# A change to a kernel

A Trainium2 kernel in raw Bass. Each change is traced through the code before it is run; then its result is given, and at the end why.

## The inputs

From the reference program:

~~~python
D_MODEL = 2048
BATCH = 1
SEQ = 256
DEPTH = 1
MLA_HEADS = 16
MLA_Q_RANK = 512
MLA_KV_RANK = 512
MLA_NOPE = 128
MLA_ROPE = 64
MLA_V = 128
MLA_QK_DIM = MLA_NOPE + MLA_ROPE
ROPE_THETA = 10000.0
FOX_HEADS = 16
FOX_HEAD_DIM = 128
FOX_FORGET_BIAS = 2.0
MLA_WIDTH = MLA_HEADS * MLA_V
FOX_WIDTH = FOX_HEADS * FOX_HEAD_DIM
MIX_WIDTH = MLA_WIDTH + FOX_WIDTH
Q_BLOCK = 128
PEER_HEADS = 8
PEER_QUERY_DIM = 256
PEER_HALF = PEER_QUERY_DIM // 2
PEER_N_KEYS = 128
PEER_N_EXPERTS = PEER_N_KEYS * PEER_N_KEYS
PEER_TOPK = 16
PEER_BLOCK = 128
NORM_EPS = 1e-6
IN_SPLIT_SIZES = (MLA_Q_RANK, MLA_KV_RANK, MLA_ROPE,
                  FOX_WIDTH, FOX_WIDTH, FOX_WIDTH, FOX_HEADS,
                  MLA_WIDTH, FOX_WIDTH)
IN_WIDTH = sum(IN_SPLIT_SIZES)
IN_SPLIT_POINTS = tuple(sum(IN_SPLIT_SIZES[:i + 1]) for i in range(len(IN_SPLIT_SIZES) - 1))
DEPTH_2 = 2
D_MIX = D_MODEL
A_HEADS = 4
A_HEAD_DIM = 128
A_QK_HALF = A_HEAD_DIM // 2
D_A = A_HEADS * A_HEAD_DIM
def setup_inputs(seed=0):
    out = dict(first_inputs(seed))
    for name, value in second_inputs(seed + 1).items():
        if name != "x":
            out[name + "_2"] = value
    return out
def setup_inputs(seed=0):
    import zlib
    import numpy as np
    out = dict(_drawn_inputs(seed))
    spreads = {}
    factors = {'mix_norm_g': 3.51,
     'b_gate': 6.904,
     'mla_q_latent_g': 7.251,
     'mla_kv_latent_g': 6.288,
     'mla_q_norm_g': 7.778,
     'mla_k_norm_g': 7.678,
     'fox_q_norm_g': 5.106,
     'fox_k_norm_g': 5.751,
     'diff_lambda_2': 6.771,
     'diff_head_gain_2': 30.409,
     'conv_b_2': 8.0,
     'conv_ln_g_2': 31.742,
     'conv_ln_b_2': 28.775}
    for name, (base, spread) in spreads.items():
        noise = np.random.default_rng([zlib.crc32(name.encode()), seed]).standard_normal(out[name].shape)
        drawn = base * np.exp(spread * noise) if base else spread * noise
        out[name] = __import__('jax').numpy.asarray(drawn.astype(out[name].dtype))
    for name, factor in factors.items():
        out[name] = (out[name] * factor).astype(out[name].dtype)
    return out
~~~

## The kernel

This version passes the check below. Parts that the changes do not touch are left out, as marked.

~~~python
import math
from contextlib import ExitStack
import numpy as np
import concourse.bass as bass
from concourse import mybir
F32 = mybir.dt.float32
U32 = mybir.dt.uint32
I32 = mybir.dt.int32
ALU = mybir.AluOpType
ACT = mybir.ActivationFunctionType
AX = mybir.AxisListType.X
P = 128
S = 256
# ... lines 14 to 28 left out
TAPS = 31
CC = 4
# ... lines 31 to 33 left out
COLS = [("qlat_g", 4), ("kvlat_g", 4), ("mq_g", 1), ("mk_g", 1), ("fq_g", 1), ("fk_g", 1),
        ("conv_w", 2 * CC * TAPS), ("conv_b", 2 * CC), ("cln_g", 2 * CC), ("cln_b", 2 * CC), ("head_g", 2),
# ... lines 36 to 41 left out
KONST = [("ident", P), ("mix_g", DC), ("ones", P), ("tri", P), ("aid", P), ("mask", S), ("iota", TOPK), ("eps6", 1), ("eps5", 1),
         ("lsc128", 1), ("lsc192", 1), ("one", 1)]
KOL = {}
NKONST = 0
for _name, _n in KONST:
    KOL[_name] = NKONST
    NKONST += _n
GROUPS = ["fox", "mla"] * 4
KINDS2 = ["diff", "dil", "dil"]
EMIX = [[0, 0, 4, 5, 0], [10, 6, 6, 6, 0]]
# ... lines 52 to 58 stand in the diff
    return list(range(NB - 1)) + ([NB - 1] if n >= 15 else []) + ([NB] if 24 <= n < 228 or n >= 256 else [])
BUF = []
for _n in range(2 * TT * SLOTS):
    BUF.append(min(allowed(_n), key=lambda b: max([m for m in range(_n) if BUF[m] == b], default=b - NB - 1)))
PREV = [max([m for m in range(n) if BUF[m] == BUF[n]], default=None) for n in range(2 * TT * SLOTS)]
ARRIVALS = [BUF[:n + 1].count(BUF[n]) for n in range(2 * TT * SLOTS)]
# ... lines 65 to 103 left out
class Count:
    def __init__(self, eng, sem):
        self.eng, self.sem, self.n = eng, sem, 0
    def add(self, ins):
        ins.then_inc(self.sem, 1)
        self.n += 1
    def own(self, back=0):
        self.eng.wait_ge(self.sem, self.n - back)
    def link(self, ins):
        self.add(ins)
        self.own()
def build(nc, a, out):
    with ExitStack() as ctx:
        def sb(name, shape, dt=F32):
            return ctx.enter_context(nc.sbuf_tensor(name, shape, dt))
        def sem(name):
            return ctx.enter_context(nc.semaphore(name))
# ... lines 121 to 127 left out
        hT = sb("hT", [P, DC, P])
# ... lines 129 to 138 left out
        psO = ctx.enter_context(nc.psum_tensor("psO", [P, 4, 512], F32))
        psX = ctx.enter_context(nc.psum_tensor("psX", [P, 2, 512], F32))
        psP = ctx.enter_context(nc.psum_tensor("psP", [P, 2, 512], F32))
        ident = kst[:, KOL["ident"]:KOL["ident"] + P]
# ... lines 143 to 150 left out
        def col(name, i=0):
            if name == "mix_g":
                return kst[:, KOL[name] + i:KOL[name] + i + 1]
            return cols[:, COL[name] + i:COL[name] + i + 1]
# ... lines 155 to 192 left out
        lat = [mN, mT_raw]
        S1 = wk(7424, 8448)
        u_n, glu_n = S1[:, 0:512], S1[:, 512:1024]
        convh = v3(wk(8448, 9080), P + TAPS - 1)
        cacc, csq = v3(wk(9080, 9592), P), v3(wk(3328, 3840), P)
# ... lines 198 to 203 stand in the diff
        mkr = v3(kv[:, 8192:9216], P)
        akc = [v3(kv[:, 3072 * l:3072 * l + 512], P) for l in range(LAYERS2)]
        avc = [kv[:, 3072 * l + 512:3072 * l + 1024] for l in range(LAYERS2)]
        bkc = [v3(kv[:, 3072 * l + 1024:3072 * l + 2048], P) for l in range(LAYERS2)]
        bvc = [kv[:, 3072 * l + 2048:3072 * l + 3072] for l in range(LAYERS2)]
# ... lines 209 to 220 left out
            return rows[:, b, :] if b < NB else hrow[:, 1 - n // (2 * SLOTS), :]
        bgrow = rows[:, 0:2, :].rearrange("p a d -> p (a d)")
        names = ["unit_used", "proj_ready", "bank_done", "x_in", "x_left_in", "x1_in", "in_in", "first_in", "booted", "gain_done", "gain_taken", "chunk_taken", "act_own", "dve_own", "pool_own",
                 "k_in", "h_norm", "xt_done", "xt_act", "xt_dve", "rope_arg", "rope_sin", "lam_dot", "lam_exp", "lat_scaled", "latT_done",
                 "latq_ready", "latk_ready", "f_abs", "f_log", "logf_ready", "f_done", "f_ready", "rhsF_ready", "rs_ready", "qk_ready",
# ... lines 226 to 232 stand in the diff
        (unit_used, proj_ready, bank_done, x_in, x_left_in, x1_in, in_in, first_in, booted, gain_done, gain_taken, chunk_taken, act_own, dve_own, pool_own,
         k_in, h_norm, xt_done, xt_act, xt_dve, rope_arg, rope_sin, lam_dot, lam_exp, lat_scaled, latT_done,
         latq_ready, latk_ready, f_abs, f_log, logf_ready, f_done, f_ready, rhsF_ready, rs_ready, qk_ready,
# ... lines 236 to 242 stand in the diff
        row_in = [sem(f"row_in{b}") for b in range(NB + 1)]
        N_IN = 4
        block = ctx.enter_context(nc.Block())
        def nk(t):
            return P * (t + 1)
# ... lines 248 to 271 left out
            return [old] if t == 0 else [old, v1]
        @block.vector
        def _(dve):
            V = nc.vector
            own = Count(dve, dve_own)
# ... lines 277 to 283 stand in the diff
                k, b = s % SLOTS, BUF[n]
                dve.wait_ge(row_in[b], 16 * ARRIVALS[n])
                if s < SLOTS:
                    V.tensor_tensor_reduce(out=row_buf(n), in0=row_buf(n), in1=hrow[:, t, :], scale=1.0, scalar=0.0,
                                           op0=ALU.mult, op1=ALU.add, accum_out=dots[t][:, k:k + 1]).then_inc(row_used, 1)
                else:
                    if s == SLOTS:
                        dve.wait_ge(gelu_done, t + 1)
                        link(V.tensor_tensor(dots[t], dots[t], gates[t], ALU.mult))
                    else:
                        dve.wait_ge(row_used, n)
# ... lines 295 to 327 stand in the diff
                        own.add(V.transpose(dst[b_:b_ + 32, :, a_:a_ + 32], src[a_:a_ + 32, :, b_:b_ + 32]))
                own.own()
            def take_xT(split, how, which=range(4)):
                for r in which:
                    seen["xt"] += 1
# ... lines 333 to 335 left out
                    if how == "copy":
                        ins = V.tensor_copy(hT[:, 4 * r:4 * r + 4, :], v3(psX[:, r % 2, :], P))
                    for j in range(4):
                        c, src = 4 * r + j, psX[:, r % 2, P * j:P * (j + 1)]
                        if how in ("mix_g", "ffn_g"):
                            ins = V.tensor_scalar(hT[:, c, :], src, col(how, c), None, ALU.mult)
                        elif how == "ln":
                            ins = V.tensor_scalar(hT[:, c, :], src, col("ln_g", c), col("ln_b", c), ALU.mult, ALU.add)
                    ins.then_inc(xt_dve, 1)
# ... lines 345 to 382 left out
            def startup_end():
# ... lines 384 to 387 left out
                for l in range(LAYERS2):
# ... lines 389 to 391 left out
                    link(V.tensor_scalar(headg[:, l:l + 1], col("head_g", l), 1.0 - lam_init, None, ALU.mult))
# ... lines 393 to 422 left out
            def take_kT(kind, t, i, l):
# ... lines 424 to 427 left out
                (V.tensor_scalar(dst, src, col(gain), None, ALU.mult) if gain else V.tensor_copy(dst, src)).then_inc(kT_ready, 1)
# ... lines 429 to 440 left out
            def add_out(t, alpha, between=None, step=0.02):
                for d in range(4):
                    if between is not None:
# ... lines 444 to 447 left out
                    if alpha is None:
                        V.tensor_tensor(xv, xv, psO[:, d, :], ALU.add).then_inc(x_added, 1)
                        continue
                    sum_ = msum[:, d:d + 1]
                    if t == 1:
                        link(V.tensor_tensor_reduce(out=xv, in0=xv, in1=psO[:, d, :], scale=1.0, scalar=0.0, op0=ALU.add, op1=ALU.add,
                                                    accum_out=sum_))
                        dve.sem_inc(x_added, 1)
                    else:
                        if alpha == 0.0:
                            link(V.tensor_copy(xv, psO[:, d, :]))
                        else:
                            link(V.scalar_tensor_tensor(out=xv, in0=xv, scalar=alpha, in1=psO[:, d, :], op0=ALU.mult, op1=ALU.add))
# ... lines 461 to 483 left out
            def layer1(t, split):
# ... lines 485 to 505 left out
                for g in range(N1):
# ... lines 507 to 509 left out
                    if g == 0:
                        dve.wait_ge(latT_done, t + 1)
                        for c in range(LC):
                            ins = V.tensor_scalar(ckvT[:, c, :], psX[:, 1, P * c:P * (c + 1)], col("kvlat_g", c), None, ALU.mult)
                        ins.then_inc(latk_ready, 1)
# ... lines 515 to 541 left out
                    if turned(t, g):
# ... lines 543 to 546 left out
                        V.tensor_scalar(kT, kT, col("fk_g" if kind == "fox" else "mk_g"), None, ALU.mult).then_inc(kT_ready, 1)
# ... lines 548 to 556 left out
                    elif kind == "fox":
                        n = nk(t)
                        V.scalar_tensor_tensor(out=v3(rhsF[:, 0:HG * n], n), in0=over(FT[:, 0:n], HG), scalar=-1.0,
                                               in1=rep(ident[0:16, 4 * i:4 * i + 4], n), op0=ALU.mult, op1=ALU.mult).then_inc(rhsF_ready, 1)
# ... lines 561 to 596 left out
            def experts(t, split):
# ... lines 598 to 615 left out
                for d in range(4):
# ... lines 617 to 619 left out
                    own.add(V.scalar_tensor_tensor(out=hrow[:, t, w], in0=x_sb[:, t, w], scalar=rsh[:, t:t + 1],
                                                   in1=psO[:, d, :] if t else grow[:, w], op0=ALU.mult, op1=ALU.mult))
# ... lines 622 to 626 left out
                for i in range(4):
# ... lines 628 to 630 left out
                    link(V.tensor_copy(sc, v3(psO[:, i, :], NK)))
# ... lines 632 to 651 left out
                    dve.sem_inc(ids_ready, 1)
# ... lines 653 to 659 left out
                dve.wait_ge(top_exp, t + 1)
# ... lines 661 to 663 left out
            def finish_rows(t):
                assert peer["n"] == 2 * SLOTS * (t + 1)
                dve.wait_ge(row_used, 2 * SLOTS * (t + 1))
                dve.sem_inc(x_final, 1)
# ... lines 668 to 683 left out
            def layer2(l, t, split):
# ... lines 685 to 691 left out
                if r == 3:
                    add_out(0, 0.0)
                    layer_end(1, 0, 2)
                    link(V.tensor_scalar(x_sb[:, 1, :], x_sb[:, 1, :], ALPHA, None, ALU.mult))
                    dve.wait_ge(bias_in, 64)
                    add_mask(slice(0, P), lnc_far)
                if r == 4:
                    link(V.scalar_tensor_tensor(out=x_sb[:, 1, :], in0=x_sb[:, 1, :], scalar=ALPHA, in1=ln_g0, op0=ALU.mult, op1=ALU.mult))
                    link(V.scalar_tensor_tensor(out=x_sb[:, 1, :], in0=ln_b0, scalar=ALPHA, in1=x_sb[:, 1, :], op0=ALU.mult, op1=ALU.add))
# ... lines 701 to 706 stand in the diff
                    if t == 1:
                        dve.wait_ge(chunk_taken, CH["b", l, t, "q", g] + 1)
                        turn(qT, v3(q_raw, P))
                        dve.sem_inc(qT_ready, 1)
                    if g:
# ... lines 712 to 716 left out
                            take_y(CH["b", l, t, "gate", g - 1])
                        if t == 1:
                            turn(mT, v3(mN, P))
                            if g == 1:
                                link(V.tensor_scalar(mT_raw, mT_raw, headg[:, l:l + 1], None, ALU.mult))
# ... lines 722 to 729 stand in the diff
                            dve.sem_inc(csum_ready, 1)
                        dve.wait_ge(cm_done, r)
                        link(V.tensor_scalar(cmean, psX[:, 1, 0:P], 1.0 / 512, None, ALU.mult))
                        link(V.tensor_tensor(cacc, cacc, over(cmean, CC), ALU.subtract))
                        dve.sem_inc(cc_ready, 1)
                        if t == 1:
                            dve.wait_ge(csq_ready, r)
                            link(V.tensor_reduce(cmean, csq.rearrange("p c s -> p s c"), AX, ALU.add))
                            dve.sem_inc(csum_ready, 1)
# ... lines 739 to 741 left out
                        link(V.tensor_tensor(cacc, cacc, over(crs, CC), ALU.mult))
                        for c in range(CC):
                            own.add(V.tensor_scalar(cacc[:, c, :], cacc[:, c, :], col("cln_g", l * CC + c), col("cln_b", l * CC + c),
                                                    ALU.mult, ALU.add))
                        own.own()
                        dve.sem_inc(cn_ready, 1)
                    if t == 0 and l == 0 and g == 0:
                        mix(0.15)
# ... lines 750 to 761 stand in the diff
                    if t == 1 and kind != "diff":
                        turn_P(t)
                    if kind == "diff":
                        mix(early[3])
                        softmax_in(kind, t, i, S1, 1)
# ... lines 767 to 843 left out
        def _(pool):
            own = Count(pool, pool_own)
            T = nc.gpsimd.tensor_tensor
            def gather(n):
                t, s = divmod(n, 2 * SLOTS)
                k, b = s % SLOTS, BUF[n]
                if s < SLOTS and s % 32 == 0:
                    pool.wait_ge(ids_ready, 4 * t + s // 32 + 1)
                if n == 15:
                    pool.wait_ge(ids_ready, 4)
                if BUF[n] == NB and NB not in BUF[:n]:
                    pool.wait_ge(xt_done, 12)
                if PREV[n] is not None:
                    pool.wait_ge(row_used, PREV[n] + 1)
                pool.indirect_dma_start(out=row_buf(n), out_offset=None, in_=a["peer_u" if s < SLOTS else "peer_v"],
                                        in_offset=bass.IndirectOffsetOnAxis(ap=eid[t][:, k:k + 1], axis=0)).then_inc(row_in[b], 16)
            def conv(l, t, step):
                k, second = divmod(step, 2)
                w4 = cols[:, COL["conv_w"] + l * CC * TAPS:COL["conv_w"] + (l + 1) * CC * TAPS].rearrange("p (c k) -> p c k", k=TAPS)
                bias4 = cols[:, COL["conv_b"] + l * CC:COL["conv_b"] + (l + 1) * CC]
                wk_ = w4[:, :, k:k + 1].to_broadcast([P, CC, P])
                moved = convh[:, :, k:k + P]
                if step == 0:
                    pool.wait_ge(h_in, 2 * t + l + 1)
                    head = convh[:, :, 0:TAPS - 1]
                    own.link(nc.gpsimd.tensor_copy(head, hist[l]))
                if not second:
                    own.link(T(cacc if k == 0 else csq, moved, wk_, ALU.mult))
                elif k == 0:
                    own.link(T(cacc, cacc, rep(bias4, P), ALU.add))
                else:
                    own.link(T(cacc, cacc, csq, ALU.add))
                if step == 2 * TAPS - 1:
                    pool.sem_inc(conv_done, 1)
# ... lines 878 to 884 left out
            for l in range(LAYERS2):
                for step in range(2 * TAPS):
                    conv(l, 1, step)
# ... lines 888 to 901 left out
        def _(sp):
            sp.dma_start(x_sb[:, 0, 0:D // 2], a["x"][:, 0, 0:D // 2]).then_inc(x_left_in, 16)
            sp.dma_start(x_sb[:, 0, D // 2:D], a["x"][:, 0, D // 2:D]).then_inc(x_in, 16)
            for u, (p, row, n, how, count) in enumerate(STREAM):
                if (p, row) == (("b", 0, 1), 0):
                    sp.wait_ge(row_used, 4 * SLOTS - 4)
# ... lines 908 to 921 left out
        def _(act):
# ... lines 923 to 928 left out
            def rsqrt_(dst, src, scale, eps, bias=None):
                own.link(A(dst, src, ACT.Ln, bias=eps, scale=scale))
                return A(dst, dst, ACT.Exp, scale=-0.5, **({} if bias is None else {"bias": kc(bias)}))
            def norm_x(t):
# ... lines 933 to 938 left out
                else:
                    for d in range(4):
                        w = slice(512 * d, 512 * (d + 1))
                        A(hrow[:, t, w], x_sb[:, t, w], ACT.Copy, scale=rsx[:, t:t + 1]).then_inc(h_norm, 1)
            def take_xT(split, how, which=range(4)):
                for r in which:
# ... lines 945 to 948 left out
                    if how == "copy":
                        ins = A(hT[:, 4 * r:4 * r + 4, :], v3(psX[:, r % 2, :], P), ACT.Copy)
                    for j in range(4):
                        c, src = 4 * r + j, psX[:, r % 2, P * j:P * (j + 1)]
                        if how in ("mix_g", "ffn_g"):
                            ins = A(hT[:, c, :], src, ACT.Copy, scale=col(how, c))
                        elif how == "ln":
                            ins = A(hT[:, c, :], src, ACT.Identity, scale=col("ln_g", c), bias=col("ln_b", c))
                    ins.then_inc(xt_act, 1)
            def startup():
                act.dma_start(kst[:, 0:P + DC], a["konst"][:, 0:P + DC]).then_inc(first_in, 16)
                act.wait_ge(booted, 1)
                own.link(A(vart[:, 5:6], vart[:, 4:5], ACT.Copy))
# ... lines 962 to 966 left out
            def exps(W, t, u):
# ... lines 968 to 970 left out
                for j in range(HG):
                    ins = A(W4[:, j, :], W4[:, j, :], ACT.Exp, bias=negm[:, 4 * u + j:4 * u + j + 1],
                            accum_out=lsum[:, 4 * u + j:4 * u + j + 1])
                ins.then_inc(exp_done, 1)
            def take_PT(t):
# ... lines 976 to 978 left out
                A(PT[:, 0:n], psX[:, :, :].rearrange("p b s -> p (b s)")[:, 0:n], ACT.Copy).then_inc(PT_ready, 1)
            def take_mT(dst, scale=None):
                seen["m"] += 1
                act.wait_ge(mT_done, seen["m"])
                (A(dst, v3(psX[:, 0, :], P), ACT.Copy) if scale is None else
                 A(dst, v3(psX[:, 0, :], P), ACT.Copy, scale=scale)).then_inc(mT_ready, 1)
            def take_qT(gain=None):
                seen["qkT"] += 1
                act.wait_ge(qkT_done, seen["qkT"])
                (A(qT, v3(psX[:, 0, :], P), ACT.Copy, scale=col(gain)) if gain else
                 A(qT, v3(psX[:, 0, :], P), ACT.Copy)).then_inc(qT_ready, 1)
            def layer1(t, split):
# ... lines 991 to 996 left out
                by = {} if t else {"scale": rsx[:, 0:1]}
                for m, (name, junk) in enumerate((("cq", q_raw), ("ckv", k_raw))):
                    src = taken(("a", t, name, 0))
                    A(lat[m], src, ACT.Copy, **by)
# ... lines 1001 to 1005 left out
                A(smr, src[:, 0:80], ACT.Copy, **by)
                A(rr[:, 0:ROPE], src[:, 0:ROPE], ACT.Square, accum_out=sspe, **by).then_inc(chunk_taken, 1)
                A(lat[0], lat[0], ACT.Copy, scale=rs_lat[:, 0:1])
                A(lat[1], lat[1], ACT.Copy, scale=rs_lat[:, 1:2]).then_inc(lat_scaled, 1)
                if t == 1:
                    act.wait_ge(top_sub, 1)
                    A(gates[0], gates[0], ACT.Exp).then_inc(top_exp, 1)
                act.wait_ge(f_abs, t + 1)
                own.link(A(flg, fab, ACT.Exp, scale=-1.0))
                A(flg, flg, ACT.Ln, bias=kc("one")).then_inc(f_log, 1)
                for g in range(N1):
                    kind, i = GROUPS[g], nth(g)
                    if kind == "fox":
                        src = taken(("a", t, "q", g))
                        A(q_raw, src, ACT.Copy, **by)
                        if t == 0:
                            act.wait_ge(PT_ready, g)
                        for j in range(HG):
                            h = slice(P * j, P * (j + 1))
                            ins = A(S0[:, h], src[:, h], ACT.Square, accum_out=ss[:, j:j + 1], **by)
                        ins.then_inc(chunk_taken, 1)
                    else:
                        A(q192[:, :, 0:P], v3(taken(("a", t, "q", g)), P), ACT.Copy).then_inc(chunk_taken, 1)
                        own.add(A(q192[:, :, P:192], v3(taken(("a", t, "r", g))[:, 0:256], ROPE), ACT.Copy))
# ... lines 1030 to 1033 left out
                        for j in range(HG):
                            ins = A(S0[:, 192 * j:192 * (j + 1)], q192[:, j, :], ACT.Square, accum_out=ss[:, j:j + 1])
                        ins.then_inc(chunk_taken, 1)
                    if g == 0:
                        act.wait_ge(latT_done, t + 1)
                        for c in range(LC):
                            ins = A(cqT[:, c, :], psX[:, 0, P * c:P * (c + 1)], ACT.Copy, scale=col("qlat_g", c))
                        ins.then_inc(latq_ready, 1)
                    src = taken(("a", t, "k", g))
                    byk = by if kind == "fox" else {}
                    A(k_raw, src, ACT.Copy, **byk)
                    for j in range(HG):
                        h = slice(P * j, P * (j + 1))
                        ins = A(PT[:, h], src[:, h], ACT.Square, accum_out=ss[:, 4 + j:5 + j], **byk)
                    ins.then_inc(chunk_taken, 1)
                    act.wait_ge(chunk_taken, CH["a", t, "k", g] + 1)
                    if kind == "fox":
                        own.link(A(rs, ss, ACT.Ln, bias=kc("eps6"), scale=1.0 / P))
                    else:
                        own.add(A(rs[:, 0:4], ss[:, 0:4], ACT.Ln, bias=kc("eps6"), scale=1.0 / 192))
                        own.link(A(rs[:, 4:8], ss[:, 4:8], ACT.Ln, bias=epspe, scale=1.0 / 192))
                    A(rs[:, 0:4], rs[:, 0:4], ACT.Exp, scale=-0.5, bias=kc("lsc128" if kind == "fox" else "lsc192"))
                    A(rs[:, 4:8], rs[:, 4:8], ACT.Exp, scale=-0.5).then_inc(rs_ready, 1)
                    if t and g and kind == "fox":
                        take_mT(mT)
                    A(value_parts(kind, i, 0, t)[-1], taken(("a", t, "v", g)), ACT.Copy, **byk).then_inc(chunk_taken, 1)
                    if t and g and kind == "mla":
                        take_mT(mT)
                    if turned(t, g):
                        seen["turned"] += 1
                        act.wait_ge(q_turned, seen["turned"])
                        A(qT, qT, ACT.Copy, scale=col("fq_g" if kind == "fox" else "mq_g")).then_inc(qT_ready, 1)
                    else:
                        take_qT("fq_g" if kind == "fox" else "mq_g")
                    if kind == "mla" and not turned(t, g):
                        seen["rT"] += 1
                        act.wait_ge(rT_done, seen["rT"])
                        A(qrT, v3(psX[:, 0, 0:256], P), ACT.Copy).then_inc(qT_ready, 1)
# ... lines 1072 to 1087 left out
                if t:
                    act.dma_start(bias2[:, :, P:S], a["bias_t"][:, :, P:S]).then_inc(bias_in, 16)
                    act.dma_start(lnc, a["log_count"][:, :, P:S]).then_inc(bias_in, 16)
            def gain_row():
                act.dma_start(grow, bass.AP(tensor=a["ffn_row"].tensor, offset=0, ap=[[0, P], [1, D]])).then_inc(grow_in, 16)
            def experts(t, split):
# ... lines 1094 to 1111 left out
                for i in range(5):
                    if i:
                        act.wait_ge(pqT_done, 4 * t + i)
                        A((qT, kT1)[(i - 1) % 2], v3(psX[:, (i - 1) % 2, :], P), ACT.Copy).then_inc(pqT_ready, 1)
                    if i < 4:
                        A((q_raw, k_raw)[i % 2], taken(("e", t, "pq", i)), ACT.Copy, scale=rsh[:, t:t + 1]).then_inc(chunk_taken, 1)
# ... lines 1118 to 1123 stand in the diff
                if l == 0 and t == 1:
                    layer_squares(0, 2)
                A(u_n, taken(("b", l, t, "u", 0)), ACT.Copy).then_inc(chunk_taken, 1)
                if r == 3:
                    act.dma_start(bias2[:, :, 0:P], a["bias_t"][:, :, 0:P]).then_inc(bias_in, 16)
                    act.dma_start(lnc_far, a["log_count"][:, :, 0:P]).then_inc(bias_in, 16)
                A(glu_n, taken(("b", l, t, "glu", 0)), ACT.Sigmoid).then_inc(chunk_taken, 1)
# ... lines 1131 to 1139 stand in the diff
                            ins = A(S1[:, h], psX[:, 1, h], ACT.Square, accum_out=hss[:, j:j + 1])
                        ins.then_inc(ysq_ready, 1)
                        act.wait_ge(yss_ready, r)
# ... lines 1143 to 1151 stand in the diff
                        act.wait_ge(cv_done, r)
                        rsqrt_(crs, psX[:, 1, P:2 * P], 1.0 / 512, kc("eps5")).then_inc(crs_ready, 1)
                    if g == 0:
                        if r == 1:
                            act.wait_ge(top_sub, 2)
                            A(gates[1], gates[1], ACT.Exp).then_inc(top_exp, 1)
                        act.wait_ge(hT_done, r)
                        A(convh[:, :, TAPS - 1:], v3(psX[:, 0, :], P), ACT.Copy).then_inc(h_in, 1)
                    A(value_parts(kind, i, l, t)[-1], taken(("b", l, t, "v", g)), ACT.Copy).then_inc(chunk_taken, 1)
                    if r == 3 and g < 2:
# ... lines 1162 to 1170 stand in the diff
                            act.wait_ge(cn_ready, r)
                            A(cacc, cacc, ACT.Silu).then_inc(conv_act, 1)
                        if t == 0:
                            take_PT(t)
                        else:
                            act.wait_ge(mT_ready, 2 * N1 + 4 * (r - 1) + g)
# ... lines 1177 to 1182 left out
                A(q_raw, taken(("b", l, t, "pw", 0)), ACT.Copy).then_inc(chunk_taken, 1)
# ... lines 1184 to 1189 left out
            def layer_squares(t, r):
# ... lines 1191 to 1199 left out
                A(vart[:, 2:3], ssl[:, 1:2], ACT.Sqrt, scale=1.0 / D, bias=vart[:, 0:1]).then_inc(sd_ready, 1)
# ... lines 1201 to 1213 left out
        def _(pe):
            MM = nc.tensor.matmul
# ... lines 1216 to 1228 left out
            def units(c, q0, q1, nu, src, wide=512, begun=False):
                for q in range(q0, q1):
                    w = v3(unit()[:, 0:4 * wide], wide)
                    for k in range(4):
                        kk = 4 * q + k
                        last = MM(psP[:, c % 2, 0:wide], src[:, kk, :], w[:, k, :], start=(kk == 0 and not begun),
                                  stop=(kk == 4 * nu - 1))
                    last.then_inc(proj_ready if q == nu - 1 else unit_used, 1)
            def x_first(split, src, ready, key, between=None):
                back = []
                def turn(r):
                    ready(r)
                    for j in range(4):
                        c = 4 * r + j
                        last = TR(psX[:, r % 2, P * j:P * (j + 1)], src[:, P * c:P * (c + 1)], ident)
# ... lines 1244 to 1250 left out
                for q in range(4):
# ... lines 1252 to 1254 left out
                    elif q == 2 and between is not None:
                        between()
                    units(c, q, q + 1, 4, hT)
            def out_units(k0, k1, src, first, last_group=False):
                if first and k0 == 0:
                    first()
                for k in range(k0, k1):
                    w = v3(unit(), 512)
                    for d in range(4):
                        last = MM(psO[:, d, :], src[:, k, :], w[:, d, :], start=(bool(first) and k == 0), stop=False)
                    last.then_inc(unit_used, 1)
            def fin_units(src):
                pe.wait_ge(mT_ready, n_["mT"])
                for d in range(4):
                    w = v3(unit(), 512)
                    for k in range(4):
                        last = MM(psO[:, d, :], src[:, k, :], w[:, k, :], start=False, stop=(k == 3))
# ... lines 1272 to 1281 left out
            def a_step(kind):
                pe.wait_ge(mT_ready, n_["mT"])
                q4 = q192 if kind == "mla" else v3(q_raw, P)
                for j in range(HG):
                    TR(psX[:, 0, P * j:P * (j + 1)], q4[:, j, 0:P], ident)
                for j in range(HG):
                    last = TR(psX[:, 1, P * j:P * (j + 1)], v3(k_raw, P)[:, j, :], ident)
# ... lines 1289 to 1291 left out
            def r_step():
                pe.wait_ge(qT_ready, n_["q"])
                pe.wait_ge(kT_ready, n_["k"])
                for j in range(2):
                    TR(psX[:, 0, P * j:P * (j + 1)], rr[:, P * j:P * (j + 1)], ident)
                for j in range(2):
                    last = TR(psX[:, 1, P * j:P * (j + 1)], kr[:, P * j:P * (j + 1)], ident)
# ... lines 1299 to 1301 left out
            def b_step(kind, t, i, l, u):
# ... lines 1303 to 1308 left out
                if not plain:
                    n_["rhs"] += 1
                    pe.wait_ge(rhsF_ready, n_["rhs"])
                    for b in range(t + 1):
                        MM(psX[:, b, :], ones[0:16, :], rhsF[:, 512 * b:512 * (b + 1)], start=True, stop=False)
# ... lines 1314 to 1317 left out
                for j in range(HG):
                    for m, kT in enumerate(keys):
                        o = scores_of(j, m)
                        if kind == "diff":
                            h = slice(64 * u, 64 * u + 64)
                            last = MM(o, qT[h, j, :], kT[h, j, :], start=True, stop=True)
                        elif kind == "mla":
                            MM(o, qT[:, j, :], kT[:, j, :], start=(j % 2 == 0 and m == 0), stop=False)
                        else:
                            bank_ends = m == t and (j == HG - 1 or (t == 1 and j == 1))
                            last = MM(o, qT[:, j, :], kT[:, j, :], start=plain, stop=(plain or bank_ends))
                if kind == "mla":
                    for j in range(HG):
                        h = slice(64 * (j // 2), 64 * (j // 2) + 64)
                        for m, krT in enumerate(rope_parts(i, t)):
                            last = MM(scores_of(j, m), qrT[h, j % 2, :], krT[h, j % 2, :], start=False, stop=(j % 2 == 1 and m == t))
# ... lines 1334 to 1336 left out
            def c_step(t, combined=None):
                if combined is None:
# ... lines 1339 to 1342 left out
                for j in range(HG):
                    for m in range(t + 1):
                        last = TR(X[:, j, P * m:P * (m + 1)], W[:, j, P * m:P * (m + 1)], ident)
                last.then_inc(pT_done, 1)
                n_["pT"] += 1
            def d_step(kind, t, i, l, v_chunk):
# ... lines 1349 to 1351 left out
                for j in range(HG):
                    for m, v in enumerate(vals):
                        last = MM(psX[:, 1, P * j:P * (j + 1)], PT4[:, j, P * m:P * (m + 1)], v[:, P * j:P * (j + 1)],
                                  start=(m == 0), stop=(m == t))
                last.then_inc(y_done, 1)
            def e_step():
# ... lines 1358 to 1360 left out
                for j in range(HG):
                    last = TR(psX[:, 0, P * j:P * (j + 1)], mN[:, P * j:P * (j + 1)], ident)
                last.then_inc(mT_done, 1)
                n_["mT"] += 1
            def latents(t):
                pe.wait_ge(lat_scaled, t + 1)
                for m in range(2):
                    for c in range(LC):
                        last = TR(psX[:, m, P * c:P * (c + 1)], lat[m][:, P * c:P * (c + 1)], ident)
                last.then_inc(latT_done, 1)
            def forget_sums(t):
# ... lines 1372 to 1375 left out
                MM(psX[:, 0, 0:16], tri, logf[:, t, :], start=True, stop=(t == 0))
                if t:
                    MM(psX[:, 0, 0:16], ones, logf[:, 0, :], start=False, stop=True)
                last = MM(psX[0:16, 0, P:2 * P], logf[:, t, :], tri, start=True, stop=(t == 0))
                if t:
                    last = MM(psX[0:16, 0, P:2 * P], logf[:, 0, :], ones, start=False, stop=True)
                last.then_inc(f_done, 1)
            def gate_begin(t, g):
# ... lines 1384 to 1389 left out
                MM(psP[:, c % 2, :], selb[:, P * m:P * (m + 1)], bgt, start=True, stop=False)
                return c
            def layer1(t, split):
# ... lines 1393 to 1403 left out
                for k in range(DC):
                    last = MM(psP[:, c % 2, 0:80], hT[:, k, :], w[:, k, :], start=(k == 0), stop=(k == DC - 1))
# ... lines 1406 to 1409 left out
                def outs(k0, k1, g):
                    pe.wait_ge(mT_ready, n_["mT"])
                    out_units(k0, k1, mT, (lambda: pe.wait_ge(sc_taken, 4 * t)) if g == 1 else None)
# ... lines 1413 to 1493 left out
            def experts(t, split):
                def keys_T(i):
# ... lines 1496 to 1499 left out
                    for j in range(4):
                        last = TR(psX[:, i % 2, P * j:P * (j + 1)], src[:, P * j:P * (j + 1)], ident)
                    last.then_inc(pqT_done, 1)
                def scores(i):
# ... lines 1504 to 1509 left out
                    for j in range(4):
                        last = MM(psO[:, i, P * j:P * (j + 1)], (qT, kT1)[i % 2][:, j, :], skT[:, 4 * i + j, :], start=True, stop=True)
# ... lines 1512 to 1523 left out
            def gain_over():
                for d in range(4):
                    for j in range(4):
                        last = MM(psO[:, d, P * j:P * (j + 1)], col("ffn_g", 4 * d + j).to_broadcast([P, P]), ident, start=True, stop=True)
                    last.then_inc(gain_done, 1)
            def layer2(l, t, split):
                r = 2 * t + l + 1
                before = 8 + 4 * (2 * t + l)
                if l == 0:
# ... lines 1533 to 1542 stand in the diff
                    pe.wait_ge(sc_taken, 8)
                def residual():
                    for c in range(DC):
                        MM(psO[:, c // 4, P * (c % 4):P * (c % 4 + 1)], hT[:, c, :], aid, start=False, stop=False)
                e_move = no_e_step if t else e_step
                def c_move(t_, combined=None):
                    no_c_step() if t_ else c_step(t_, combined)
                def a_move(kind):
                    no_a_step() if t else a_step(kind)
                units(begin2("glu", 0), 0, 4, 4, hT)
# ... lines 1553 to 1568 stand in the diff
                    if g == 2:
                        if t:
                            pe.wait_ge(csum_ready, 2 * l + 1)
                            MM(psX[:, 1, 0:P], ones, crs, start=True, stop=True).then_inc(cm_done, 1)
                        else:
                            pe.wait_ge(conv_dve, l + 1)
                            for m in range(CC):
                                last = MM(psX[:, 1, 0:P], ones, cacc[:, m, :], start=(m == 0), stop=(m == CC - 1))
                            last.then_inc(cm_done, 1)
                        units(c, 0, 2, 4, hT)
                        if t:
                            pe.wait_ge(csum_ready, 2 * l + 2)
                            MM(psX[:, 1, P:2 * P], ones, cmean, start=True, stop=True).then_inc(cv_done, 1)
                        else:
                            pe.wait_ge(csq_ready, r)
                            for m in range(CC):
                                last = MM(psX[:, 1, P:2 * P], ones, csq[:, m, :], start=(m == 0), stop=(m == CC - 1))
                            last.then_inc(cv_done, 1)
# ... lines 1587 to 1593 stand in the diff
                            pe.wait_ge(h_gated, r)
# ... lines 1595 to 1601 stand in the diff
                        pe.wait_ge(chunk_taken, CH["b", l, t, "k", g] + 1)
# ... lines 1603 to 1613 stand in the diff
                        if l and t == 0 and g == 1:
                            residual()
                        outs(1, 4, g)
                        c = begin2("gate", g)
                        units(c, 0, 2, 4, hT)
                        c_move(t)
                        units(c, 2, 4, 4, hT)
                c = begin2("gate", 3)
# ... lines 1622 to 1626 left out
                c = begin2("pw", 0)
                pe.wait_ge(conv_act, r)
                units(c, 0, 1, 1, cacc)
# ... lines 1630 to 1651 left out
def stream1(i):
# ... lines 1653 to 1655 left out
    units = []
    for name, g, q in order1():
# ... lines 1658 to 1674 left out
        else:
            part = {"q": qu[:, heads, 0:P], "r": qu[:, heads, P:192], "k": ku[:, heads, 0:P], "v": ku[:, heads, P:256]}[name]
            units.append(tile_k(part.reshape(LAT, -1)))
# ... lines 1678 to 1683 left out
    units = []
# ... lines 1685 to 1703 left out
def layouts(i):
# ... lines 1705 to 1724 left out
    cw = i["conv_dw_2"].transpose(0, 2, 1).reshape(LAYERS2 * CC, P, TAPS).transpose(1, 0, 2).reshape(P, -1)
# ... lines 1726 to 1735 left out
        np.eye(P, dtype=f), vec(i["mix_norm_g"][0]), np.ones((P, P), f), upper, np.eye(P, dtype=f) * f(ALPHA), mask,
# ... lines 1737 to 1756 left out
~~~

## The check

Each version is built for the chip and then run in the instruction-level simulator with its race detector on. The run must end, and the outputs must be finite and agree with the reference within bounds. A version can fail by a data race, a semaphore race, a deadlock, NaN or inf, wrong values, a read of memory that it has not written, or a refusal by the build. The simulator fills memory that was never written with NaN and refuses most reads of bytes that still belong to an earlier tile.

## Change 1, to the kernel above

~~~diff
--- before.py
+++ after.py
@@ -52,7 +52,6 @@
 MIX1 = [14, 28, 21, 35, 21, 34, 20, 33, 25]
 GELU1 = 4
 MIX2 = [[20, 33, 63], [43, 32, 53]]
-CONV_SLOTS = [58, 50]
 LN_SPLIT = 1536
 LN_POOL = [slice(LN_SPLIT, 1792), slice(1792, D)]
 def allowed(n):
@@ -198,6 +197,7 @@
         hist = [v3(wk(9592 + 120 * l, 9712 + 120 * l), TAPS - 1) for l in range(LAYERS2)]
         crs, cmean = wk(512, 640), wk(640, 768)
         mTc = qT
+        diag = [csq, cacc]
         maskF = v3(wk(512, 1024), P)
         fkc, mkc = v3(kv[:, 0:2048], P), v3(kv[:, 4096:6144], P)
         fvc, mvc = kv[:, 2048:4096], kv[:, 6144:8192]
@@ -226,7 +226,7 @@
                  "qkT_done", "q_turned", "rT_done", "qT_ready", "kT_ready", "s_done", "shifted", "exp_done", "p_ready", "pT_done", "PT_ready",
                  "y_done", "ysq_ready", "yss_ready", "yrs_ready", "m_ready", "mT_done", "mT_ready", "x_added", "ssx_ready",
                  "ssum_ready", "rsx_ready", "grow_in", "sk_in", "pqT_done", "pqT_ready", "sc_done", "sc_taken", "top_sub",
-                 "top_exp", "ids_ready", "row_used", "gelu_done", "x_final", "bias_in", "h_gated", "hT_done", "h_in", "conv_done", "csum_ready", "conv_dve",
+                 "top_exp", "ids_ready", "row_used", "gelu_done", "x_final", "bias_in", "h_gated", "hT_done", "h_in", "conv_done", "conv_head", "diag_ready", "diag_used", "csum_ready", "conv_dve",
                  "cm_done", "cc_ready", "csq_ready", "cv_done", "crs_ready", "cn_ready", "conv_act", "xh_ready",
                  "lnrow_in", "x_norm", "x_norm_pool", "rs_final", "out0_sem", "out_sem", "bgrow_in", "gate_biased", "ln_part", "sq_done", "var_ready", "sd_ready"]
         sems = {n: sem(n) for n in names}
@@ -236,7 +236,7 @@
          qkT_done, q_turned, rT_done, qT_ready, kT_ready, s_done, shifted, exp_done, p_ready, pT_done, PT_ready,
          y_done, ysq_ready, yss_ready, yrs_ready, m_ready, mT_done, mT_ready, x_added, ssx_ready,
          ssum_ready, rsx_ready, grow_in, sk_in, pqT_done, pqT_ready, sc_done, sc_taken, top_sub,
-         top_exp, ids_ready, row_used, gelu_done, x_final, bias_in, h_gated, hT_done, h_in, conv_done, csum_ready, conv_dve,
+         top_exp, ids_ready, row_used, gelu_done, x_final, bias_in, h_gated, hT_done, h_in, conv_done, conv_head, diag_ready, diag_used, csum_ready, conv_dve,
          cm_done, cc_ready, csq_ready, cv_done, crs_ready, cn_ready, conv_act, xh_ready,
          lnrow_in, x_norm, x_norm_pool, rs_final, out0_sem, out_sem, bgrow_in, gate_biased, ln_part, sq_done, var_ready, sd_ready) = (sems[n] for n in names)
         arrived = [sem(f"unit_arrived{i}") for i in range(RING)]
@@ -277,7 +277,6 @@
             link = own.link
             seen = {"xt": 0, "qkT": 0, "rT": 0, "s": 0, "exp": 0, "y": 0, "rs": 0, "bank": 0, "sc": 0}
             peer = {"n": 0, "lo": 0, "hi": 0}
-            conv = {"k": None, "l": 0, "slots": 0}
             def slot():
                 n = peer["n"]
                 t, s = divmod(n, 2 * SLOTS)
@@ -295,33 +294,11 @@
                     V.scalar_tensor_tensor(out=x_sb[:, t, :], in0=row_buf(n), scalar=dots[t][:, k:k + 1], in1=x_sb[:, t, :],
                                            op0=ALU.mult, op1=ALU.add).then_inc(row_used, 1)
                 peer["n"] += 1
-            def conv_tap(l, k):
-                if k == 0:
-                    dve.wait_ge(h_in, l + 1)
-                    own.add(V.memset(convh[:, :, 0:TAPS - 1], 0.0))
-                    link(V.tensor_copy(hist[l], convh[:, :, P:P + TAPS - 1]))
-                for c in range(CC):
-                    w = col("conv_w", (l * CC + c) * TAPS + k)
-                    if k == 0:
-                        own.add(V.tensor_scalar(cacc[:, c, :], convh[:, c, 0:P], w, col("conv_b", l * CC + c), ALU.mult, ALU.add))
-                    else:
-                        own.own(CC - 1)
-                        own.add(V.scalar_tensor_tensor(out=cacc[:, c, :], in0=convh[:, c, k:k + P], scalar=w, in1=cacc[:, c, :],
-                                                       op0=ALU.mult, op1=ALU.add))
-                own.own()
-                if k == TAPS - 1:
-                    dve.sem_inc(conv_dve, 1)
             def stage(m):
                 peer["lo"], peer["hi"] = peer["hi"], peer["hi"] + m
             def mix(f):
                 while peer["n"] < peer["lo"] + round((peer["hi"] - peer["lo"]) * f):
                     slot()
-                    conv["slots"] += 1
-                    if conv["k"] is not None and conv["slots"] * TAPS >= CONV_SLOTS[conv["l"]] * conv["k"]:
-                        next_tap()
-            def next_tap():
-                conv_tap(conv["l"], conv["k"])
-                conv["k"] = conv["k"] + 1 if conv["k"] < TAPS - 1 else None
             def turn(dst, src):
                 for a_ in range(0, P, 32):
                     for b_ in range(0, P, 32):
@@ -701,6 +678,8 @@
                 mix(early[0])
                 dve.wait_ge(chunk_taken, CH["b", l, t, "glu", 0] + 1)
                 V.tensor_tensor(u_n, u_n, glu_n, ALU.mult).then_inc(h_gated, 1)
+                if r == 1:
+                    V.memset(convh[:, :, 0:TAPS - 1], 0.0).then_inc(conv_head, 1)
                 for g, kind in enumerate(KINDS2):
                     i = max(g - 1, 0)
                     at_y, at_kT, at_s = (early[:3], (0.2, 0.6, 0.65), (0.12 * last, 0.36 * last, 0.39 * last))[g]
@@ -722,8 +701,6 @@
                             dve.sem_inc(mT_ready, 1)
                     if g == 2:
                         mix(0.24 * last)
-                        while t == 0 and conv["k"] is not None:
-                            next_tap()
                         if t == 1:
                             dve.wait_ge(conv_done, l + 1)
                             link(V.tensor_reduce(crs, cacc.rearrange("p c s -> p s c"), AX, ALU.add))
@@ -750,12 +727,16 @@
                         dve.wait_ge(bias_in, 32)
                         add_mask(slice(P, S), lnc)
                     mix(at_kT)
+                    if t == 0 and g == 1:
+                        dve.wait_ge(diag_used, TAPS * (l + 1))
+                        for c in range(CC):
+                            own.add(V.tensor_scalar(cacc[:, c, :], psO[:, 0, P * c:P * (c + 1)], col("conv_b", l * CC + c), None, ALU.add))
+                        link(V.tensor_copy(hist[l], convh[:, :, P:P + TAPS - 1]))
+                        dve.sem_inc(conv_dve, 1)
                     if t == 0:
                         take_kT(kind, t, i, l)
                     elif g < 2:
                         turn_k(kind, i, l, g)
-                    if t == 0 and g == 0:
-                        conv.update(k=0, l=l, slots=0)
                     mix(at_s)
                     softmax_in(kind, t, i, S0, 0)
                     seen["exp"] += 1
@@ -1118,6 +1099,16 @@
             def gelu(t):
                 act.wait_ge(row_used, 2 * SLOTS * t + SLOTS)
                 A(dots[t], dots[t], ACT.Gelu).then_inc(gelu_done, 1)
+            def diagonals(l, t, k0, k1):
+                if t:
+                    return
+                for k in range(k0, k1):
+                    n = l * TAPS + k
+                    if n >= 2:
+                        act.wait_ge(diag_used, n - 1)
+                    for c in range(CC):
+                        ins = A(diag[n % 2][:, c, :], ident, ACT.Copy, scale=col("conv_w", (l * CC + c) * TAPS + k))
+                    ins.then_inc(diag_ready, 1)
             def layer2(l, t, split):
                 r = 2 * t + l + 1
                 take_xT(split, "copy" if l == 0 else "ln")
@@ -1131,9 +1122,11 @@
                 for g, kind in enumerate(KINDS2):
                     i = max(g - 1, 0)
                     if g == 1 and t == 0:
+                        diagonals(l, t, 8, 16)
                         take_PT(t)
                     A(q_raw, taken(("b", l, t, "q", g)), ACT.Copy, scale=(64 if kind == "diff" else P) ** -0.5).then_inc(chunk_taken, 1)
                     if g == 1:
+                        diagonals(l, t, 16, 20)
                         act.wait_ge(y_done, y_count(l, t))
                         for j in range(HG):
                             h = slice(P * j, P * (j + 1))
@@ -1143,9 +1136,15 @@
                         rsqrt_(hss, hss, 1.0 / P, kc("eps5")).then_inc(yrs_ready, 1)
                     if r == 3 and g < 2:
                         ln_row((ln_g, ln_g0)[g], "ln_g", (D, 0)[g])
+                    if g == 1:
+                        diagonals(l, t, 20, 24)
                     A(k_raw, taken(("b", l, t, "k", g)), ACT.Copy).then_inc(chunk_taken, 1)
+                    if g == 1:
+                        diagonals(l, t, 24, 28)
                     if g and t == 0:
                         take_mT(mT, headg[:, l:l + 1] if g == 1 else None)
+                    if g == 1:
+                        diagonals(l, t, 28, TAPS)
                     if g == 2:
                         act.wait_ge(cc_ready, r)
                         A(csq, cacc, ACT.Square).then_inc(csq_ready, 1)
@@ -1162,9 +1161,13 @@
                         ln_row((ln_b, ln_b0)[g], "ln_b", (D, 0)[g])
                     if t == 0:
                         take_qT()
+                    if g == 0:
+                        diagonals(l, t, 0, 4)
                     exps(S0, t, 0)
                     if g == 0:
+                        diagonals(l, t, 4, 6)
                         exps(S1, t, 1)
+                        diagonals(l, t, 6, 8)
                         A(gate, taken(("b", l, t, "gate", g)), ACT.Silu).then_inc(chunk_taken, 1)
                     else:
                         if g == 2:
@@ -1533,10 +1536,28 @@
                     x_first(split, x_sb[:, t, :], lambda r_: pe.wait_ge(x_final, t + 1), ("b", l, t, "u", 0))
                 else:
                     x_first(split, x_sb[:, t, :], lambda r_: pe.wait_ge(xh_ready, 4 * t + r_ + 1), ("b", l, t, "u", 0))
+                def conv_units(c, q0, q1, k):
+                    for q in range(q0, q1):
+                        units(c, q, q + 1, 4, hT)
+                        if t == 0:
+                            taps(k + 2 * (q - q0), min(k + 2 * (q - q0) + 2, TAPS))
+                def taps(k0, k1):
+                    for k in range(k0, k1):
+                        if k == 0:
+                            free_O()
+                            pe.wait_ge(conv_head, 1)
+                        n = l * TAPS + k
+                        pe.wait_ge(diag_ready, n + 1)
+                        for m in range(CC):
+                            last = MM(psO[:, 0, P * m:P * (m + 1)], diag[n % 2][:, m, :], convh[:, m, k:k + P], start=(k == 0 and m == 0),
+                                      stop=(k == TAPS - 1 and m == CC - 1))
+                        last.then_inc(diag_used, 1)
                 def begin2(name, g):
                     return begin(("b", l, t, name, g))
                 def outs(k0, k1, g):
                     pe.wait_ge(mT_ready, n_["mT"])
+                    if t == 0 and g == 1 and k0 == 0:
+                        pe.wait_ge(conv_dve, l + 1)
                     out_units(k0, k1, mT, free_O if g == 1 else None)
                 def free_O():
                     pe.wait_ge(x_added, before)
@@ -1553,16 +1574,17 @@
                 for g, kind in enumerate(KINDS2):
                     i = max(g - 1, 0)
                     prev = (KINDS2[g - 1], t, max(g - 2, 0), l, CH["b", l, t, "v", g - 1]) if g else None
-                    units(begin2("q", g), 0, 4, 4, hT)
+                    part = conv_units if g == 1 else lambda c_, q0, q1, k: units(c_, q0, q1, 4, hT)
+                    part(begin2("q", g), 0, 4, 8)
                     if g == 1:
                         c_move(t, r)
                     if g == 2:
                         d_step(*prev)
                     c = begin2("k", g)
-                    units(c, 0, 2, 4, hT)
+                    part(c, 0, 2, 16)
                     if g == 1:
                         d_step(*prev)
-                    units(c, 2, 4, 4, hT)
+                    part(c, 2, 4, 20)
                     if g == 2:
                         e_move()
                     c = begin2("v", g)
@@ -1587,7 +1609,7 @@
                         units(c, 2, 4, 4, hT)
                         pe.wait_ge(crs_ready, r)
                     else:
-                        units(c, 0, 2, 4, hT)
+                        part(c, 0, 2, 24)
                         if g == 1:
                             e_move()
                         else:
@@ -1595,7 +1617,7 @@
                             for j in range(CC):
                                 last = TR(psX[:, 0, P * j:P * (j + 1)], u_n[:, P * j:P * (j + 1)], ident)
                             last.then_inc(hT_done, 1)
-                        units(c, 2, 4, 4, hT)
+                        part(c, 2, 4, 28)
                     if g == 0:
                         pe.wait_ge(h_in, r)
                     if t == 0:
@@ -1603,11 +1625,11 @@
                     a_move(kind)
                     if g == 0:
                         c = begin2("gate", 0)
-                        units(c, 0, 1, 4, hT)
+                        conv_units(c, 0, 1, 0)
                         b_step(kind, t, i, l, 0)
-                        units(c, 1, 2, 4, hT)
+                        conv_units(c, 1, 2, 2)
                         b_step(kind, t, i, l, 1)
-                        units(c, 2, 4, 4, hT)
+                        conv_units(c, 2, 4, 4)
                     else:
                         outs(0, 1, g)
                         b_step(kind, t, i, l, 0)
~~~

### Trace

1. The hunks in order.
   - `CONV_SLOTS` is removed.
   - `diag = [csq, cacc]` names two existing buffers, `wk(3328, 3840)` and `wk(9080, 9592)`.
   - Semaphores `conv_head`, `diag_ready`, `diag_used` are added, in the same position in both lists.
   - DVE loses `conv_tap`, `next_tap` and the conv part of `mix`. It gains one memset of convh's head at r = 1, and at t = 0, g = 1 a read of psO bank 0 into cacc, the hist copy and the `conv_dve` increment.
   - ACT gains `diagonals`, cut into k ranges 0-4, 4-6, 6-8, 8-16, 16-20, 20-24, 24-28, 28-31.
   - PE gains `taps`, `conv_units` and a `conv_dve` wait before the first `outs` of g = 1.
   - q, k and v units at g = 1 and gate units at g = 0 go through the interleaved form.

2. Arithmetic. `diag[n % 2][:, m, :]` is ident scaled per partition by the tap weight. A matmul gives lhsT.T @ rhs, so row p becomes w[p] * convh[p, m, k:k+128]. The weight index `(l * CC + c) * TAPS + k` equals the removed one, and conv_b is added once at the end. The last tap reads columns 30 to 157 of 158. ACT writes 30 to 157 and the memset writes 0 to 29, so no off-diagonal zero multiplies an unwritten word of convh. Values agree up to fp32 rounding.

3. PSUM bits. Does `start` only at k = 0, m = 0 accumulate properly in bank 0? The Trainium skill's PSUM page says the first flagged matmul clears the whole bank's bits, and later unflagged ones overwrite where clear and add where set. So m = 1, 2, 3 at k = 0 overwrite, and k = 1 to 30 add. Interleaved `start=True` matmuls go to psP or psX, which are other banks. The first psO write by `out_units` comes only after `pe.wait_ge(conv_dve, l + 1)`, by which time DVE has read the bank.

4. Is psO free at k = 0? `free_O` waits `x_added >= before` and `sc_taken >= 8`. At l = 0 before = 8, two layer-1 passes of four. At l = 1 before = 12, and r = 1's residual must be in x before layer r = 2 transposes it through `xh_ready`. Both levels are reached before the gate of g = 0, so psO is free and nothing circular appears.

5. Diagonal double buffer. Tap n needs tap n-2 consumed, which is diag_used = n-1, and `act.wait_ge(diag_used, n - 1)` matches. n = 2 waits 1; n = 15 waits 14; n = 30 waits 29; n = 31 waits 30; n = 61 waits 60. PE waits diag_ready n + 1. Only the last of four instructions increments on each side; each queue completes in order, as the skill states for ACT's strict FIFO and for MATMULs.

6. Handover between layers. n = 31 writes cacc on ACT while layer 0's cacc fed `units(c, 0, 1, 1, cacc)`. ACT has since taken chunk "pw", whose proj_ready follows those reads. n = 32 writes csq, read by PE before cv_done, which ACT waited on. At the end of a layer DVE writes cacc after diag_used 31 or 62, when both diagonals are consumed, and ACT's Square into csq follows cc_ready from DVE. All are ordered.

7. Deadlock, g = 0. PE finishes `a_move`, so ACT gets through `take_qT` and makes diagonals 0 and 1. PE gate q0 then runs taps 0, 1, giving diag_used 2, which frees 2 and 3. ACT goes on to exps(S0). PE runs b_step 0, q1 and taps 2, 3, giving diag_used 4. ACT makes 4 and 5 (levels 3, 4) after exps(S0), which needs only b_step 0 and DVE. PE b_step 1 comes before taps 4; exps(S1) needs that b_step, not the taps. Diagonals 6 and 7 need diag_used 5 and 6, from taps 4, 5. The gate's proj_ready comes at q3, behind taps 5. This closes.

8. Deadlock, g = 1. ACT makes 8-16 before `take_PT`; PE runs taps 8-15 during q and only then `c_move`, so the order agrees. After q is taken come 16-20, matched by k's q0, q1, then d_step against ACT's y_done wait. Then 20-24 matches k's q2, q3; 24-28 matches v's q0, q1; e_move matches take_mT; 28-31 matches v's q2, q3, where min(32, 31) stops at 31. Each psP `begin` needs an earlier chunk ACT has already taken. No cycle forms.

9. Does DVE's wait `diag_used >= TAPS * (l + 1)` block anything needed for tap 30? PE needs p_ready and m_ready from DVE, both produced before the wait (g = 0 softmax, `diff_y` of g = 1). `kT_ready` comes after, but the b_step that needs it follows `outs(0, 1, 1)`, which of DVE's increments behind that wait needs only conv_dve. Could ACT stand in gelu(1), waiting for slots behind this wait? It needs row_used 384. The ACT g = 0 and g = 1 code printed has no gelu call, so no such wait stands between a layer's first diagonal and its tap 30.

10. Removed waits. DVE no longer waits h_in. The hist copy reads convh columns 128-157: ACT increments h_in, PE waits it at g = 0 before a tap, then diag_used reaches DVE. ACT's next write of convh at r = 2 follows hT_done, after PE's conv_dve wait, so the hist read is covered. Pool's head write and hist read at t = 1 wait h_in 3, downstream of all of these.

11. Head memset. It now runs beside ACT's tail write; columns 0-29 and 30-157 of each chunk are disjoint bytes. PE waits conv_head 1 before tap 0 of each layer. At l = 1 there is no second memset. Do the zeros survive? The printed writers of convh are ACT's tail write and Pool's head copy at t = 1, after h_in 3. Another tenant of `wk(8448, 9080)` would be in left-out lines.

12. Earlier occupancy of csq. ACT now writes it from g = 0 at t = 0, earlier than the Square. Pool already writes csq alongside attention at t = 1, so the attention scratch also used there does not overlap it. Older tenants read by PE or DVE lie behind qkT_done through the q and k projections; the full wk map is left out.

13. Operands. ACT Copy with a [P,1] scale and the DVE PSUM read with one PSUM tensor are legal; Pool touches no PSUM. conv_dve follows `link`, which waits for all four cacc writes and the hist copy.

14. Weighing. No printed line yields a fault. The riskiest new access is PE's use of psO bank 0 before the out projection, closed by `free_O` on one side and by `pe.wait_ge(conv_dve, l + 1)` on the other. What remains is a hidden alias of convh's head or csq. The forecast is that the version passes.

Verdict before the run: it passes the check (chance of passing: 83 in 100).

### Result

The version passed the check. It also gave the right result on a Trainium2 chip.

## Why change 1 passed

A near version failed with a data race:

~~~text
PsumBankConflict: PSUM bank conflict (core 0): DVE READ(psO) and the earlier PE WRITE(psO) both use PSUM bank 0, partitions 0-31, and nothing orders them: the earlier instruction is PE instruction #2182 and engine DVE is only synchronized with PE instructions through #2170.
Prior Instruction I-12501 :  PE Matmult out=[dt.float32@psO_set+384:[[2048, 128], [1, 128]]] in=[dt.float32@work_set+8952:[[9984, 128], [1, 128]], dt.float32@work_set+3712:[[9984, 128], [1, 128]]] start_tensor_calc=False stop_tensor_calc=True tile_size=(128, 128) tile_position=(0, 0)  update:S[diag_used]++1
[cut]
~~~

From that version to this one (the hunks that bear on the fault; 2 others are left out):

~~~diff
--- before.py
+++ after.py
@@ -729,5 +729,5 @@
                     mix(at_kT)
                     if t == 0 and g == 1:
-                        dve.wait_ge(conv_summed, l + 1)
+                        dve.wait_ge(diag_used, TAPS * (l + 1))
                         for c in range(CC):
                             own.add(V.tensor_scalar(cacc[:, c, :], psO[:, 0, P * c:P * (c + 1)], col("conv_b", l * CC + c), None, ALU.add))
@@ -1553,6 +1553,4 @@
                                       stop=(k == TAPS - 1 and m == CC - 1))
                         last.then_inc(diag_used, 1)
-                        if k == TAPS - 1:
-                            pe.sem_inc(conv_summed, 1)
                 def begin2(name, g):
                     return begin(("b", l, t, name, g))
~~~

The change moves the convolution's sum into psO bank 0, where DVE must read what PE has just written. The place that could most easily break is that read. `dve.wait_ge(diag_used, TAPS * (l + 1))` keeps it right. Its count is raised by `last.then_inc(diag_used, 1)` on the last matmul of each tap, so 31 and 62 mean that the sum is finished. The near version waited on `conv_summed`, raised by a standalone `pe.sem_inc(conv_summed, 1)`.

The message names the unordered matmul: psO +384, `stop_tensor_calc=True`, with `update:S[diag_used]++1`. Work offset 3712 is csq plus 384, and 8952 is convh plus 3 * 158 + 30, so this is m = 3 of k = 30 at l = 0. DVE was ordered with PE only through #2170, not #2182.

The deciding rule comes from the Trainium skill's PSUM page: an increment on an engine instruction fires at its completion, while one executed by the sequencer waits only for dispatch. The message agrees.

On the other side, `free_O` guards the first tap, and `pe.wait_ge(conv_dve, l + 1)` holds the out projection until `link` has covered DVE's reads. The near version on a chip: not run. By the same page it could read an unfinished sum or raise a collision.

The trace in hindsight. The forecast was right. Step 5 decided it, by noting that the last matmul carries the increment and that MATMULs complete in order. Step 9 took up the DVE wait only as a possible deadlock, and step 14 ranked the two outer guards of bank 0 above it, so the exact read of the near failure was closed only through steps 5 and 6. Recounted: waits of 1, 14, 29, 30 and 60 for n = 2, 15, 30, 31 and 61; row_used 384; h_in 3. Steps 8, 11 and 12 rest partly on left-out lines: the psP `begin`, other users of convh's head, and the work map around csq. The passing run settles those doubts for this version, in the simulator and by its result on the chip.

To carry over. When another engine's read of PSUM moves behind a matmul series, check that the awaited count is raised by the last matmul itself or a later one and not by a standalone PE semaphore increment with no covering PE wait or drain before it, then recount its level for each layer.
